# A change to a kernel

A Trainium2 kernel in raw Bass. Each change is traced through the code before it is run; then its result is given, and at the end why.

## The inputs

From the reference program:

~~~python
D_MODEL = 2048
BATCH = 1
SEQ = 128
DEPTH = 2
DEC_BATCH = 1
DEC_SEQ = 512
PAST_LEN = 128
GRID_W = 64
HEAD_DIM = 128
ATT_HEADS = 8
ATT_KV_HEADS = 2
ATT_WIDTH = ATT_HEADS * HEAD_DIM
KV_WIDTH = ATT_KV_HEADS * HEAD_DIM
CONV_WIDTH = D_MODEL // 4
GLA_HEADS = 4
GLA_DK = 64
GLA_DV = 128
GLA_KW = GLA_HEADS * GLA_DK
GLA_VW = GLA_HEADS * GLA_DV
GLA_RANK = 16
GLA_TAU = 16.0
GLA_CHUNK = 64
Q_BLOCK = 128
ROPE_THETA = 10000.0
EPS = 1e-6
MIX_WIDTH = ATT_WIDTH + CONV_WIDTH + GLA_VW
PROJ_SIZES = (ATT_WIDTH, KV_WIDTH, KV_WIDTH, ATT_WIDTH,
              CONV_WIDTH, CONV_WIDTH, CONV_WIDTH, CONV_WIDTH,
              GLA_KW, GLA_KW, GLA_VW, GLA_VW, 2 * GLA_RANK)
SPLIT_POINTS = tuple(int(s) for s in np.cumsum(PROJ_SIZES)[:-1])
IN_WIDTH = sum(PROJ_SIZES)
kernel_name = "hybrid_diffusion_prefix_trunk_step"
_drawn_inputs = setup_inputs
def setup_inputs(seed: int = 0) -> dict:
    key = jax.random.key(seed)
    ks = jax.random.split(key, 20)
    f32 = jnp.float32
    nrm = lambda k, s: jax.random.normal(k, s, f32)
    return {
        "x_prompt": nrm(ks[0], (BATCH, SEQ, D_MODEL)),
        "x_sample": nrm(ks[1], (DEC_BATCH, DEC_SEQ, D_MODEL)),
        "cache_k": nrm(ks[2], (DEC_BATCH, DEPTH, PAST_LEN, ATT_KV_HEADS, HEAD_DIM)),
        "cache_v": nrm(ks[3], (DEC_BATCH, DEPTH, PAST_LEN, ATT_KV_HEADS, HEAD_DIM)),
        "state_gla": 0.5 * nrm(ks[4], (DEC_BATCH, DEPTH, 2, GLA_HEADS, GLA_DK, GLA_DV)),
        "c": nrm(ks[5], (DEC_BATCH, D_MODEL)),
        "c_ctx": nrm(ks[6], (D_MODEL,)),
        "w_mod": 0.5 * nrm(ks[7], (DEPTH, D_MODEL, 3 * D_MODEL)) * D_MODEL ** -0.5,
        "b_mod": 0.01 * nrm(ks[8], (DEPTH, 3 * D_MODEL)),
        "norm_w": 1.0 + 0.02 * nrm(ks[9], (DEPTH, D_MODEL)),
        "w_in": nrm(ks[10], (DEPTH, D_MODEL, IN_WIDTH)) * D_MODEL ** -0.5,
        "q_norm_w": 1.0 + 0.02 * nrm(ks[11], (DEPTH, HEAD_DIM)),
        "k_norm_w": 1.0 + 0.02 * nrm(ks[12], (DEPTH, HEAD_DIM)),
        "conv_w": nrm(ks[13], (DEPTH, 3, CONV_WIDTH)) * 3 ** -0.5,
        "gla_a_up": nrm(ks[14], (DEPTH, 2, GLA_RANK, GLA_KW)) * GLA_RANK ** -0.5,
        "gla_a_bias": 0.1 * nrm(ks[15], (DEPTH, 2, GLA_KW)),
        "gla_norm_w": 1.0 + 0.02 * nrm(ks[16], (DEPTH, GLA_DV)),
        "w_out": nrm(ks[17], (DEPTH, MIX_WIDTH, D_MODEL)) * MIX_WIDTH ** -0.5,
        "final_norm_w": 1.0 + 0.02 * nrm(ks[18], (D_MODEL,)),
    }
def setup_inputs(seed=0):
    import zlib
    import numpy as np
    out = dict(_drawn_inputs(seed))
    spreads = {}
    factors = {'cache_k': 8.0,
     'cache_v': 8.0,
     'state_gla': 8.0,
     'q_norm_w': 8.0,
     'k_norm_w': 8.516,
     'gla_norm_w': 8.0,
     'final_norm_w': 8.019}
    for name, (base, spread) in spreads.items():
        noise = np.random.default_rng([zlib.crc32(name.encode()), seed]).standard_normal(out[name].shape)
        drawn = base * np.exp(spread * noise) if base else spread * noise
        out[name] = __import__('jax').numpy.asarray(drawn.astype(out[name].dtype))
    for name, factor in factors.items():
        out[name] = (out[name] * factor).astype(out[name].dtype)
    return out
~~~

## The kernel

This version passes the check below. Parts that the changes do not touch are left out, as marked.

~~~python
from contextlib import ExitStack
import numpy as np
import concourse.bass as bass
from concourse import mybir
F32 = mybir.dt.float32
F32R = mybir.dt.float32r
ALU = mybir.AluOpType
ACT = mybir.ActivationFunctionType
AX = mybir.AxisListType
P = 128
SEQ, DEC, PAST = 128, 512, 128
TOK = DEC + SEQ
TT = TOK // P
DEPTH = 2
D = 2048
KT = D // P
HD = 128
HEADS, KVH = 8, 2
GROUP = HEADS // KVH
KEYS = DEC + PAST
CH = 64
NCH = TOK // CH
DEC_CH = DEC // CH
GLA_H, DK, DV, RANK = 4, 64, 128, 16
PAIRS = GLA_H // 2
TAU = 16.0
GRID_W = 64
EPS = 1e-6
ATT_W, KV_W, CONV_W, GKW, GVW = HEADS * HD, KVH * HD, D // 4, GLA_H * DK, GLA_H * DV
CONV_T = CONV_W // P
SIZES = [ATT_W, KV_W, KV_W, ATT_W, CONV_W, CONV_W, CONV_W, CONV_W, GKW, GKW, GVW, GVW]
T_AQ, T_AK, T_AV, T_AG, T_CH, T_CB, T_CC, T_CG, T_GQ, T_GK, T_GV, T_GG, T_LR = [
    int(x) // P for x in np.cumsum([0] + SIZES)]
RUNS = [(T_AQ, (T_AG - T_AQ) // 2, False), (T_GQ, (T_GG - T_GQ) // 2, False), (T_AG, (T_CH - T_AG) // 2, True),
        (T_GG, (T_LR - T_GG) // 2, True)]
RUN_PAIRS = sum(n for _, n, _ in RUNS)
IN_PAIRS = RUN_PAIRS + HEADS
FENCES = 4
OUT_PAIRS = KT // 2
HALF_K = KT // 2
assert HEADS == HALF_K
MOD_T = 3 * KT
MOD_N = 512
MOD_CHUNKS = 3 * D // MOD_N
MOD_STEP = MOD_T // RUN_PAIRS
FILL = KT // PAIRS
LR_W = 2 * RANK
R_BMOD, R_NORM, R_Q, R_K = 0, MOD_T, MOD_T + KT, MOD_T + KT + 1
R_CONV = R_K + 1
R_ABIAS = R_CONV + 3 * CONV_T
R_GNORM = R_ABIAS + 2 * PAIRS
ROWS = R_GNORM + 1
HALF = TOK // 2
AT = 512 - HALF
CLAMP = 40.0 * TAU
STATES = DEC_CH + 1 + SEQ // CH + 1
def state_at(z, chunk):
    if chunk < DEC_CH:
        return chunk if z == 0 else DEC_CH - 1 - chunk
    n = chunk - DEC_CH
    return DEC_CH + 1 + (n if z == 0 else SEQ // CH - 1 - n)
STEPS = [(n, DEC_CH - 1 - n) for n in range(DEC_CH - 1)] + [(DEC_CH + n, NCH - 1 - n) for n in range(SEQ // CH)]
NAMES = """gla_lr_in x_part0 x_part1 rows_in x_in consts_in rows_turned vecs_ready head_ready embed_turned x_taken x_squared
# ... lines 64 to 74 left out
SEED = 1
SEEDED = """x_acc x_part0 x_part1 conv_out wmod_used0 wmod_used1 wmod_used2 wmod_used3 split0 split1 mod_half mod_acc
# ... lines 77 to 79 left out
def backbone(nc, io):
    with ExitStack() as ctx:
        def sb(name, shape, dtype=F32, stack=ctx):
            return stack.enter_context(nc.sbuf_tensor(name, shape, dtype))
        s = {name: ctx.enter_context(nc.semaphore(name)) for name in NAMES}
        proj_dram = nc.dram_tensor("proj_scratch", [T_LR + 1, P, TOK], F32)
        x_dram = nc.dram_tensor("x_scratch", [P, KT, TOK], F32)
# ... lines 87 to 90 left out
        vecs = sb("vecs", [P, DEPTH, ROWS])
# ... lines 92 to 94 left out
        mod_raw = sb("mod_raw", [P, DEPTH, MOD_T, 2])
        mod = sb("mod", [P, MOD_T, 2])
# ... lines 97 to 103 left out
        rstd = sb("rstd", [P, TOK])
        r_a = sb("r_a", [P, TOK])
        r_b = sb("r_b", [P, TOK])
        with ExitStack() as proj_space:
            def ps_(name, shape, dtype=F32, stack=proj_space):
                return sb(name, shape, dtype, stack)
# ... lines 110 to 112 left out
                def mx(name, shape, dtype=F32, stack=mixers):
                    return sb(name, shape, dtype, stack)
# ... lines 115 to 158 left out
        psP = [ctx.enter_context(nc.psum_tensor(f"psP{i}", [P, 1024], F32)) for i in range(2)]
        psT = ctx.enter_context(nc.psum_tensor("psT", [P, 1024], F32))
        psO = ctx.enter_context(nc.psum_tensor("psO", [P, 1024], F32))
        FIRST, SECOND = IN_PAIRS, IN_PAIRS + OUT_PAIRS
        per_layer = IN_PAIRS + 2 * OUT_PAIRS
        block = ctx.enter_context(nc.Block())
        def fence(eng, n):
            eng.drain().then_inc(s["phase_over"], 1)
            eng.wait_ge(s["phase_over"], 4 * n)
        @block.sync
        def _(sp):
# ... lines 170 to 187 left out
            def weight_pair(w, first, i, occ):
                for slot in range(2):
                    sp.wait_ge(s[f"split{slot}"], occ + i + SEED)
                    sp.dma_start(raw[slot][:], w[:, :, bass.ds((i * 2 + slot) * P + first * P, P)])\
                        .then_inc(s[f"raw_in{slot}"], 16)
# ... lines 193 to 197 left out
                    sp.dma_start(wmod[q][:], wm[:, q * KT // 4:(q + 1) * KT // 4, bass.ds(i * MOD_N, MOD_N)])\
                        .then_inc(s[f"wmod_in{q}"], 16)
            def mod_weights(l, u):
                nxt = io["w_mod"][l + 1].rearrange("(k p) n -> p k n", p=P)
                for hf, used in enumerate(("mod_half", "mod_acc")):
                    sp.wait_ge(s[used], u + l * RUN_PAIRS + SEED)
                    sp.dma_start(mraw[hf][:], nxt[:, hf * KT // 2:(hf + 1) * KT // 2, bass.ds(u * MOD_STEP * P, MOD_STEP * P)])\
                        .then_inc(s[f"mraw_in{hf}"], 16)
            for l in range(DEPTH):
                occ = l * per_layer
                w_in = io["w_in"][l].rearrange("(k p) n -> p k n", p=P)
                if l > 0:
                    weight_pair(w_in, 0, 0, occ)
                sp.wait_ge(s["phase_over"], 4 * (FENCES * l + 1))
                sp.dma_start(x_dram[:], xf[:]).then_inc(s["x_saved"], 16)
                if l + 1 < DEPTH:
                    mod_weights(l, 0)
                before = 0
                for run, (first, pairs, _) in enumerate(RUNS):
                    with sp.Fori(int(run == 0), pairs) as i:
                        weight_pair(w_in, first, i, occ + before)
                        if l + 1 < DEPTH:
                            mod_weights(l, i + before)
                    before += pairs
                sp.wait_ge(s["split0"], occ + RUN_PAIRS + SEED)
                sp.dma_start(raw[0][:, :, 0:LR_W], w_in[:, :, T_LR * P:T_LR * P + LR_W]).then_inc(s["lr_in"], 16)
                sp.wait_ge(s["phase_over"], 4 * (FENCES * l + 2))
# ... lines 225 to 248 left out
                def half_weights(half, j, i, base):
                    sp.wait_ge(s[f"split{j % 2}"], occ + base + i + SEED)
                    sp.dma_start(raw[j % 2][:, 0:HALF_K, :], w_out[:, half * HALF_K:(half + 1) * HALF_K,
                                                                   bass.ds(i * (2 * P) + j % 2 * P, P)])\
                        .then_inc(s[f"raw_in{j % 2}"], 16)
                def old_x(j, i):
                    sp.dma_start(old[j % 2][:], x_dram[:, bass.ds(i * 2 + j % 2, 1), :].rearrange("p a t -> p (a t)"))\
                        .then_inc(s[f"old_in{j % 2}"], 16)
                def conv_in(j):
                    sp.wait_ge(s["conv_out"], 2 * (j + l * CONV_T) + SEED)
                    for m, first in enumerate((T_CH, T_CB, T_CC)):
                        sp.dma_start(cin[:, m, :], proj_dram[j + first]).then_inc(s["conv_in"], 16)
                def fill_in(j):
                    if j >= 2:
                        half_weights(0, j, j // 2, FIRST)
                    sp.wait_ge(s[f"x_part{j % 2}"], 16 * (l * OUT_PAIRS + j // 2) + SEED)
                    old_x(j, j // 2)
# ... lines 266 to 320 left out
        def _(pe):
            def spread(out, lhsT, rhs, start=True, stop=True):
                pe.matmul(out[:, 0:512], lhsT, rhs[:, 0:512], start=start, stop=stop)
                return pe.matmul(out[:, 512:TOK], lhsT, rhs[:, 512:TOK], start=start, stop=stop)
# ... lines 325 to 373 left out
            def pair(i, occ, operand=None, done=0):
                for slot in range(2):
                    pe.wait_ge(s[f"split{slot}"], i + occ + 1 + SEED)
                    pe.wait_ge(s[f"taken{slot}"], i + occ + SEED)
                    project(slot, operand if slot == 0 else None, done).then_inc(s[f"tile_done{slot}"], 1)
            def project_quarter(slot, quarter, n):
# ... lines 380 to 389 left out
                if quarter == 3:
                    mm.then_inc(s[f"tile_done{slot}"], 1)
            def half_tile(j, out, n, done, waits=None):
                slot, at = j % 2, j // 2 % 2 * HALF_K
                pe.wait_ge(s[f"split{slot}"], n + 1 + SEED)
                pe.wait_ge(s[done[0]], done[1])
                for k in range(HALF_K):
                    if waits is not None and k % 2 == 0:
                        pe.wait_ge(s["mix_split"], waits + k + 2)
                    for w, x in ((high, operand_high), (high, operand_low), (low, operand_high)):
                        for half in range(2):
                            mm = pe.matmul(out[:, AT + half * HALF:AT + (half + 1) * HALF], w[slot][:, at + k, :],
                                           x[:, k, half * HALF:(half + 1) * HALF],
                                           start=(k == 0 and w is high and x is operand_high),
                                           stop=(k == HALF_K - 1 and w is low))
                mm.then_inc(s[f"tile_done{slot}"], 1)
            def mod_sums(l, u):
                pe.wait_ge(s["mod_acc"], u + l * RUN_PAIRS + 1 + SEED)
                pe.wait_ge(s["mod_taken"], u + l * RUN_PAIRS + MOD_CHUNKS // 2 + SEED)
                for n in range(MOD_STEP):
                    for v in range(2):
                        mm = pe.matmul(psT[:, 2 * n + v:2 * n + v + 1], macc[:, v, n * P:(n + 1) * P],
                                       ones[:, 0:1], start=True, stop=True)
                mm.then_inc(s["mod_summed"], 1)
            for l in range(DEPTH):
                occ = l * per_layer
                fence(pe, FENCES * l + 1)
                spread(psO, ones[:], sq_sum).then_inc(s["stat_summed"], 1)
                pair(0, occ, "x_split", KT * l)
                if l + 1 < DEPTH:
                    mod_sums(l, 0)
                before = 0
                for run, (first, pairs, _) in enumerate(RUNS):
                    with pe.Fori(int(run == 0), pairs) as i:
                        pair(i, occ + before)
                        if l + 1 < DEPTH:
                            mod_sums(l, i + before)
                    before += pairs
                pe.wait_ge(s["lr_split"], 2 * l + 2)
                pe.wait_ge(s["taken0"], occ + RUN_PAIRS + SEED)
                project(0).then_inc(s["lr_done"], 1)
                fence(pe, FENCES * l + 2)
                with pe.Fori(0, KVH) as g:
# ... lines 433 to 435 left out
                    pe.wait_ge(s["gated"], hd0 + SEED)
                    spread(psO, ones[:], ksq).then_inc(s["k_stat"], 1)
                    pe.wait_ge(s["k_normed"], kv + 1 + SEED)
                    pe.matmul(psO[:, 0:DEC], rotate[:], kn[:, 0:DEC], start=True, stop=True).then_inc(s["k_rot"], 1)
                    pe.wait_ge(s["v_in"], kv * 16 + 16)
                    pe.wait_ge(s["ck_in"], kv * 16 + 16)
# ... lines 442 to 450 left out
                        def score(i):
                            pe.wait_ge(s["probs_made"], hd * TT + i + SEED)
                            if i < TT - 1:
                                q = qr[:, i * P:(i + 1) * P]
                                pe.matmul(psP[1][:, 0:512], q, keys[:, 0:512], start=True, stop=True)
                                mm = pe.matmul(psP[1][:, 512:KEYS], q, keys[:, 512:KEYS], start=True, stop=True)
                            else:
                                mm = pe.matmul(psP[1][:, 0:SEQ], qw[:, DEC:TOK], keys[:, KEYS:KEYS + SEQ],
                                               start=True, stop=True)
                            mm.then_inc(s["scored"], 1)
                        def turn(i):
                            pe.wait_ge(s["probs_scaled"], hd * TT + i + 1)
                            pe.wait_ge(s["pt_copied"], hd * TT + i + SEED)
                            for j in range(KEYS // P if i < TT - 1 else 1):
                                mm = pe.transpose(psT[:, j * P:(j + 1) * P], probs[i % 2][:, j * P:(j + 1) * P], ident[:])
                            mm.then_inc(s["prob_turned"], 1)
# ... lines 467 to 495 left out
                with pe.Fori(0, PAIRS) as pr:
                    gp = pr + l * PAIRS
                    def fill(*tiles):
                        for f in tiles:
                            n = pr * (FILL // 2) + (f // 2 + occ + FIRST)
                            half_tile(f, psO, n, (f"taken{1 - f % 2}", n + f % 2 + SEED), l * KT if f == 0 else None)
                    fill(0, 1)
                    pe.wait_ge(s["gla_lr_in"], gp * 16 * 3 + 16 * 3)
                    pe.wait_ge(s["g_out"], gp * 2 + SEED)
                    for z in range(2):
                        spread(psP[z], aup[:, z, :], lr).then_inc(s["g_logit"], 1)
                    pe.wait_ge(s["gla_in"], gp * 16 * 6 + 16 * 6)
                    for hh in range(2):
                        pe.wait_ge(s["g_tok"], gp * 4 + hh + SEED)
                        for i in range(TT):
                            mm = pe.transpose(psT[:, i * P:(i + 1) * P], gv[:, hh, i * P:(i + 1) * P], ident[:])
# ... lines 512 to 524 left out
                                               start=True, stop=True)
                        mm.then_inc(s["g_att"], 1)
                    pe.wait_ge(s["g_hat"], gp * 4 + 4)
                    for z in range(2):
                        pe.wait_ge(s["g_tok"], gp * 4 + 2 + z + SEED)
                        for i in range(TT):
                            mm = pe.transpose(psT[:, i * P:(i + 1) * P], gm[:, z, i * P:(i + 1) * P], ident[:])
                        mm.then_inc(s["g_turned"], 1)
                    pe.wait_ge(s["g_tok"], gp * 4 + 4 + SEED)
                    pe.wait_ge(s["g_masked"], gp * TT + TT)
                    for n, (fwd, bwd) in enumerate(STEPS):
# ... lines 536 to 581 left out
        def _(act):
# ... lines 583 to 595 left out
            with act.Fori(0, MOD_CHUNKS // 2) as i:
# ... lines 597 to 601 left out
                act.activation(mod_raw[:, 0, bass.ds(i * (2 * MOD_N // P), 2 * MOD_N // P), :].rearrange("p a b -> p (a b)"),
                               psO[:, 0:4 * MOD_N // P], ACT.Copy).then_inc(s["mod_taken"], 1)
            def ln_exp(src, tmp, out, ready, n, ln_sem, exp_sem):
                act.wait_ge(s[ready], n + (SEED if ready in SEEDED else 0))
                act.activation(tmp, src, ACT.Ln).then_inc(s[ln_sem], 1)
                act.wait_ge(s[ln_sem], n)
                act.activation(out, tmp, ACT.Exp, scale=-0.5).then_inc(s[exp_sem], 1)
            for l in range(DEPTH):
                occ = l * per_layer
                fence(act, FENCES * l + 1)
                ln_exp(r_a[:], rstd[:], r_b[:], "stat_var", l + 1, "stat_ln", "stat_exp")
                act.wait_ge(s["mod_ready"], l + 1)
                with act.Fori(0, KT // 2) as i:
                    for slot in range(2):
                        act.wait_ge(s[f"scaled{slot}"], i + l * KT // 2 + 1)
# ... lines 617 to 626 left out
                for run, (first, pairs, gate) in enumerate(RUNS):
                    with act.Fori(0, pairs) as i:
                        for slot in range(2):
                            act.wait_ge(s[f"stored{slot}"], i * 16 + (before + l * IN_PAIRS) * 16 + SEED)
                            act.wait_ge(s[f"tile_done{slot}"], i + occ + before + 1 + SEED)
                            act.activation(stage[slot][:], psP[slot][:, AT:AT + TOK], ACT.Silu if gate else ACT.Copy)\
                                .then_inc(s[f"taken{slot}"], 1)
                            act.wait_ge(s[f"taken{slot}"], i + occ + before + 1 + SEED)
                            act.dma_start(proj_dram[bass.ds(i * 2 + (slot + first), 1)].rearrange("a p t -> p (a t)"),
                                          stage[slot][:]).then_inc(s[f"stored{slot}"], 16)
                        if l + 1 < DEPTH:
                            act.wait_ge(s["mod_summed"], i + before + l * RUN_PAIRS + 1 + SEED)
                            act.activation(mod_raw[:, l + 1, bass.ds((i + before) * MOD_STEP, MOD_STEP), :].rearrange("p a b -> p (a b)"),
                                           psT[:, 0:2 * MOD_STEP], ACT.Copy).then_inc(s["mod_taken"], 1)
                    before += pairs
                for slot in range(2):
                    act.wait_ge(s[f"stored{slot}"], 16 * (IN_PAIRS * l + RUN_PAIRS) + SEED)
                act.wait_ge(s["lr_done"], l + 1)
                act.activation(stage[0][0:LR_W, :], psP[0][0:LR_W, AT:AT + TOK], ACT.Copy).then_inc(s["lr_taken"], 1)
                act.wait_ge(s["lr_taken"], l + 1)
                act.dma_start(proj_dram[T_LR, 0:LR_W, :], stage[0][0:LR_W, :]).then_inc(s["lr_stored"], 16)
# ... lines 648 to 676 left out
                        def prob(i):
                            width = KEYS if i < TT - 1 else SEQ
                            act.wait_ge(s["nm_ready"], hd * TT + i + 1)
                            act.wait_ge(s["prob_turned"], hd * TT + max(i - 1, 0) + SEED)
                            act.activation(probs[i % 2][:, 0:width], psP[1][:, 0:width], ACT.Exp,
                                           bias=nm[:, i:i + 1], scale=qs[:, i:i + 1], accum_out=sums[:, i:i + 1])\
                                .then_inc(s["probs_made"], 1)
                        def take(i):
                            act.wait_ge(s["prob_turned"], hd * TT + i + 1 + SEED)
                            if i < TT - 1:
                                act.activation(probs_t[:, :, i * P:(i + 1) * P],
                                               psT[:, 0:KEYS].rearrange("p (a b) -> p a b", b=P), ACT.Copy)\
                                    .then_inc(s["pt_copied"], 1)
                            else:
                                act.activation(probs_p[:], psT[:, 0:P], ACT.Copy).then_inc(s["pt_copied"], 1)
                        def take_tile(slot):
                            n = g * GROUP + h
                            act.wait_ge(s[f"stored{slot}"], n * 16 + (RUN_PAIRS + l * IN_PAIRS) * 16 + SEED)
                            act.wait_ge(s[f"tile_done{slot}"], n + occ + RUN_PAIRS + 1 + SEED)
                            act.activation(stage[slot][:], psP[0][:, AT:AT + TOK], ACT.Copy).then_inc(s[f"taken{slot}"], 1)
                            act.wait_ge(s[f"taken{slot}"], n + occ + RUN_PAIRS + 1 + SEED)
                            act.dma_start(proj_dram[bass.ds(n * 2 + (slot + T_CH), 1)].rearrange("a p t -> p (a t)"),
                                          stage[slot][:]).then_inc(s[f"stored{slot}"], 16)
# ... lines 700 to 718 left out
                    def keep_sum(f):
                        act.wait_ge(s[f"taken{f % 2}"], pr * (FILL // 2) + (f // 2 + occ + FIRST + 1 + SEED))
                        act.dma_start(x_dram[:, bass.ds(pr * FILL + f, 1), :].rearrange("p a t -> p (a t)"), old[f % 2][:])\
                            .then_inc(s[f"x_part{f % 2}"], 16)
# ... lines 723 to 782 left out
        def _(dve):
# ... lines 784 to 793 left out
            def refine(out, v, r0, tmp, exp_sem, n, step_sem, base, scale=None):
                dve.wait_ge(s[exp_sem], n)
                dve.scalar_tensor_tensor(tmp, r0, -0.5, r0, ALU.mult, ALU.mult).then_inc(s[step_sem], 1)
                dve.wait_ge(s[step_sem], base + 1)
                dve.tensor_tensor(tmp, tmp, v, ALU.mult).then_inc(s[step_sem], 1)
                dve.wait_ge(s[step_sem], base + 2)
                return dve.scalar_tensor_tensor(out, tmp, 1.5, r0, ALU.add, ALU.mult)
            def split(slot, i, occ, whole):
                dve.wait_ge(s[f"raw_in{slot}"], (i + occ) * 16 + 16)
                dve.wait_ge(s[f"tile_done{slot}"], i + occ + SEED)
                dve.tensor_copy(high[slot][:], raw[slot][:]).then_inc(s[f"high{slot}"], 1)
                dve.wait_ge(s[f"high{slot}"], i + whole + 1)
                dve.tensor_tensor(low[slot][:], raw[slot][:], high[slot][:].bitcast(F32), ALU.subtract)\
                    .then_inc(s[f"split{slot}"], 1)
            def split_quarter(slot, quarter, n, quarters):
                if quarter == 0:
                    dve.wait_ge(s[f"raw_in{slot}"], n * 16 + 16)
                    dve.wait_ge(s[f"tile_done{slot}"], n + SEED)
                part = slice(quarter * KT // 4, (quarter + 1) * KT // 4)
                dve.tensor_copy(high[slot][:, part], raw[slot][:, part]).then_inc(s[f"high_quarter{slot}"], 1)
                dve.wait_ge(s[f"high_quarter{slot}"], quarters * 4 + quarter + 1)
                m = dve.tensor_tensor(low[slot][:, part], raw[slot][:, part], high[slot][:, part].bitcast(F32), ALU.subtract)
                if quarter == 3:
                    m.then_inc(s[f"split{slot}"], 1)
            def split_half(j, n, whole):
                slot, part = j % 2, slice(j // 2 % 2 * HALF_K, (j // 2 % 2 + 1) * HALF_K)
                dve.wait_ge(s[f"raw_in{slot}"], n * 16 + 16)
                dve.wait_ge(s[f"tile_done{slot}"], n - 1 + SEED)
                dve.tensor_copy(high[slot][:, part], raw[slot][:, 0:HALF_K]).then_inc(s[f"high{slot}"], 1)
                dve.wait_ge(s[f"high{slot}"], whole + 1)
                dve.tensor_tensor(low[slot][:, part], raw[slot][:, 0:HALF_K], high[slot][:, part].bitcast(F32),
                                  ALU.subtract).then_inc(s[f"split{slot}"], 1)
            def mix_low(at):
                with dve.Fori(0, HALF_K) as k:
                    dve.wait_ge(s["mix_high"], k + (at + 1))
                    dve.tensor_tensor(operand_low[:, bass.ds(k, 1), :], xf[:, bass.ds(k + at % KT, 1), :],
                                      operand_high[:, bass.ds(k, 1), :].bitcast(F32), ALU.subtract)\
                        .then_inc(s["mix_split"], 1)
            def add_product(dst, product, j, tile, n, loaded):
                slot = j % 2
                dve.wait_ge(s[f"tile_done{slot}"], n + 1 + SEED)
                dve.wait_ge(s[f"old_in{slot}"], loaded * 16 + 16)
                for v, part in ((0, slice(0, DEC)), (1, slice(DEC, TOK))):
                    m = dve.scalar_tensor_tensor(dst(part), product[:, AT:AT + TOK][:, part],
                                                 mod[:, bass.ds(tile + 2 * KT, 1), v:v + 1].rearrange("p a b -> p (a b)"),
                                                 old[slot][:, part], ALU.mult, ALU.add)
                m.then_inc(s[f"taken{slot}"], 1)
            def mod_tiles(u):
                dve.wait_ge(s["mod_summed"], u + SEED)
                for n in range(KT):
                    hf, k = n // (KT // 2), n % (KT // 2)
                    if k == 0:
                        dve.wait_ge(s[f"mraw_in{hf}"], u * 16 + 16)
                    for v in range(2):
                        c = cond[:, n, v:v + 1]
                        if n == 0:
                            m = dve.tensor_scalar(macc[:, v, :], mraw[hf][:, k, :], c, None, ALU.mult)
                        else:
                            if v == 0:
                                dve.wait_ge(s["mod_step0"], u * (KT - 1) + n + SEED)
                            elif n == KT // 2:
                                dve.wait_ge(s["mod_half"], u + 1 + SEED)
                            else:
                                dve.wait_ge(s["mod_step1"], u * (KT - 2) + (n if n < KT // 2 else n - 1) + SEED)
                            m = dve.scalar_tensor_tensor(macc[:, v, :], mraw[hf][:, k, :], c,
                                                         macc[:, v, :], ALU.mult, ALU.add)
                        if v == 0 and n < KT - 1:
                            m.then_inc(s["mod_step0"], 1)
                        elif v == 1 and n == KT // 2 - 1:
                            m.then_inc(s["mod_half"], 1)
                        elif v == 1 and n == KT - 1:
                            m.then_inc(s["mod_acc"], 1)
                        elif v == 1:
                            m.then_inc(s["mod_step1"], 1)
            for l in range(DEPTH):
# ... lines 869 to 871 left out
                fence(dve, FENCES * l + 1)
                dve.wait_ge(s["mod_taken"], MOD_CHUNKS // 2 + l * RUN_PAIRS + SEED)
                dve.wait_ge(s["vecs_ready"], DEPTH)
                dve.tensor_tensor(mod[:], mod_raw[:, l], vecs[:, l, R_BMOD:R_BMOD + MOD_T].unsqueeze(2)
                                  .to_broadcast([P, MOD_T, 2]), ALU.add).then_inc(s["mod_added"], 1)
                dve.wait_ge(s["mod_added"], l + 1)
                dve.scalar_tensor_tensor(mod_a[:], mod[:, KT:2 * KT, :], 1.0, vecs[:, l, R_NORM:R_NORM + KT].unsqueeze(2)
                                         .to_broadcast([P, KT, 2]), ALU.add, ALU.mult).then_inc(s["mod_ready"], 1)
                dve.wait_ge(s["stat_summed"], l + 1)
                dve.tensor_scalar(r_a[:], psO[:, 0:TOK], 1.0 / D, EPS, ALU.mult, ALU.add).then_inc(s["stat_var"], 1)
                refine(rstd[:], r_a[:], r_b[:], sq_sum[:], "stat_exp", l + 1, "stat_rs", 3 * l)\
                    .then_inc(s["stat_rs"], 1)
# ... lines 884 to 893 left out
                                          x_high[:, bass.ds(i * 2 + slot, 1), :].rearrange("p a b -> p (a b)").bitcast(F32),
                                          ALU.subtract).then_inc(s["x_split"], 1)
                split(1, 0, occ, whole)
                if l + 1 < DEPTH:
                    mod_tiles(l * RUN_PAIRS)
                before = 0
                for run, (first, pairs, _) in enumerate(RUNS):
                    with dve.Fori(int(run == 0), pairs) as i:
                        for slot in range(2):
                            split(slot, i, occ + before, whole + before)
                        if l + 1 < DEPTH:
                            mod_tiles(i + (before + l * RUN_PAIRS))
                    before += pairs
                dve.wait_ge(s["lr_in"], 16 * (l + 1))
                dve.wait_ge(s["tile_done0"], occ + RUN_PAIRS + SEED)
                dve.tensor_copy(high[0][:, :, 0:LR_W], raw[0][:, :, 0:LR_W]).then_inc(s["lr_split"], 1)
                dve.wait_ge(s["lr_split"], 2 * l + 1)
# ... lines 911 to 917 left out
                with dve.Fori(0, KVH) as g:
                    kv = g + l * KVH
                    hd0 = g * GROUP + l * HEADS
                    dve.wait_ge(s["k_stat"], kv + 1 + SEED)
                    dve.tensor_scalar(r_a[:], psO[:, 0:TOK], 1.0 / HD, EPS, ALU.mult, ALU.add).then_inc(s["k_var"], 1)
                    refine(rstd[:], r_a[:], r_b[:], ksq[:], "k_exp", kv + 1, "k_n", kv * 3).then_inc(s["k_n"], 1)
                    dve.wait_ge(s["k_n"], kv * 3 + 3)
# ... lines 925 to 934 left out
                    with dve.Fori(0, GROUP) as h:
# ... lines 936 to 953 left out
                        def row_max(i):
                            width = KEYS if i < TT - 1 else SEQ
                            dve.wait_ge(s["scored"], hd * TT + i + 1)
                            dve.tensor_reduce(mx_[:, i:i + 1], psP[1][:, 0:width], AX.X, ALU.max)\
                                .then_inc(s["max_step"], 1)
                            dve.wait_ge(s["max_step"], hd * TT + i + 1)
                            dve.tensor_scalar(nm[:, i:i + 1], mx_[:, i:i + 1], qs[:, i:i + 1], -1.0, ALU.mult, ALU.mult)\
                                .then_inc(s["nm_ready"], 1)
                        def scale_probs(i):
                            width = KEYS if i < TT - 1 else SEQ
                            dve.wait_ge(s["probs_made"], hd * TT + i + 1 + SEED)
                            dve.reciprocal(inv[:, i:i + 1], sums[:, i:i + 1]).then_inc(s["inv_ready"], 1)
                            dve.wait_ge(s["inv_ready"], hd * TT + i + 1)
                            dve.tensor_scalar(probs[i % 2][:, 0:width], probs[i % 2][:, 0:width], inv[:, i:i + 1], None,
                                              ALU.mult).then_inc(s["probs_scaled"], 1)
# ... lines 969 to 978 left out
                        dve.tensor_tensor(xf[:, bass.ds(g * GROUP + h, 1), :].rearrange("p a b -> p (a b)"),
                                          psO[:, 0:TOK], ag[:], ALU.mult).then_inc(s["gated"], 1)
                fence(dve, FENCES * l + 3)
                dve.memset(aup[:], 0.0).then_inc(s["aup_clear"], 1)
                mix_low(l * KT)
                with dve.Fori(0, PAIRS) as pr:
                    gp = pr + l * PAIRS
                    def split_fill(*tiles):
                        for f in tiles:
                            i = pr * (FILL // 2) + f // 2
                            split_half(f, i + (occ + FIRST), i + (whole + RUN_PAIRS))
                    def add_fill(f):
                        i = pr * (FILL // 2) + f // 2
                        add_product(lambda part: old[f % 2][:, part], psO, f, pr * FILL + f, i + (occ + FIRST),
                                    i + l * KT)
                    split_fill(1)
                    add_fill(0)
                    split_fill(2)
                    add_fill(1)
                    dve.wait_ge(s["g_z"], gp * 2 + 2)
                    dve.tensor_scalar(gm[:], gz[:], 0.0, None, ALU.min).then_inc(s["g_min"], 1)
                    dve.wait_ge(s["g_min"], gp + 1)
                    dve.scalar_tensor_tensor(gz[:].rearrange("p a b -> p (a b)"), gm[:].rearrange("p a b -> p (a b)"), 2.0,
# ... lines 1002 to 1070 left out
                                m.then_inc(s["g_state"], 1)
                    split_fill(7)
                    add_fill(5)
                    for hh in range(2):
                        n = gp * 2 + hh
                        dve.wait_ge(s["g_ostat"], n + 1)
                        dve.tensor_scalar(r_a[:], psT[:, 0:TOK], 1.0 / DV, EPS, ALU.mult, ALU.add).then_inc(s["g_ovar"], 1)
                        refine(rstd[:], r_a[:], r_b[:], sq_sum[:], "g_oexp", n + 1, "g_on", n * 3).then_inc(s["g_on"], 1)
                        dve.wait_ge(s["g_on"], n * 3 + 3)
                        dve.scalar_tensor_tensor(stage[hh][:], psP[hh][:, 0:TOK], vecs[:, l, R_GNORM:R_GNORM + 1], rstd[:],
                                                 ALU.mult, ALU.mult).then_inc(s["g_normed"], 1)
                        dve.wait_ge(s["g_normed"], n + 1)
                        dve.tensor_tensor(xf[:, bass.ds(pr * 2 + (KT - GLA_H + hh), 1), :].rearrange("p a b -> p (a b)"),
                                          stage[hh][:], gg[:, hh, :], ALU.mult).then_inc(s["g_out"], 1)
                        add_fill(6 + hh)
                    split_fill(8)
                fence(dve, FENCES * l + 4)
                mix_low(l * KT + HALF_K)
                def finish(i, last=False):
                    for f in range(4):
                        if not (last and f == 3):
                            after = i * 2 + (f + 1) // 2
                            split_half(f + 1, after + (occ + SECOND), after + (whole + RUN_PAIRS + OUT_PAIRS))
                        add_product(lambda part: xf[:, bass.ds(i * 4 + f, 1), part].rearrange("p a b -> p (a b)"),
                                    psP[f % 2], f, i * 4 + f, i * 2 + (f // 2 + occ + SECOND),
                                    i * 2 + (f // 2 + l * KT + OUT_PAIRS))
# ... lines 1097 to 1128 left out
                    def tap(t, dst):
                        return pool.tensor_tensor(dst, cu[:, t:t + TOK + 1],
                                                  vecs[:, l, bass.ds(j + (R_CONV + t * CONV_T), 1)]
                                                  .to_broadcast([P, TOK + 1]), ALU.mult)
# ... lines 1133 to 1155 left out
_INS = ["x_prompt", "x_sample", "cache_k", "cache_v", "state_gla", "c", "c_ctx", "w_mod", "b_mod", "norm_w", "w_in",
        "q_norm_w", "k_norm_w", "conv_w", "gla_a_up", "gla_a_bias", "gla_norm_w", "w_out", "final_norm_w"]
_OUTS = {"y_prompt": (1, SEQ, D), "y_sample": (1, DEC, D), "new_k": (1, DEPTH, SEQ, KVH, HD),
# ... lines 1159 to 1182 left out
def kernel(**inputs):
# ... lines 1184 to 1186 left out
    arrays, io = {}, {}
    given = {name: np.ascontiguousarray(inputs[name]) for name in _INS}
    given.update(tables())
    for name, a in given.items():
        arrays[f"in_{name}_dram"] = a
        io[name] = nc.dram_tensor(f"in_{name}_dram", a.shape, mybir.dt.from_np(a.dtype), kind="ExternalInput").ap()
    for name, shape in _OUTS.items():
        io[name] = nc.dram_tensor(f"out_{name}_dram", shape, F32, kind="ExternalOutput").ap()
# ... lines 1195 to 1198 left out
~~~

## The check

Each version is built for the chip and then run in the instruction-level simulator with its race detector on. The run must end, and the outputs must be finite and agree with the reference within bounds. A version can fail by a data race, a semaphore race, a deadlock, NaN or inf, wrong values, a read of memory that it has not written, or a refusal by the build. The simulator fills memory that was never written with NaN and refuses most reads of bytes that still belong to an earlier tile.

## Change 1, to the kernel above

~~~diff
--- before.py
+++ after.py
@@ -41,8 +41,11 @@
 assert HEADS == HALF_K
 MOD_T = 3 * KT
 MOD_N = 512
-MOD_CHUNKS = 3 * D // MOD_N
-MOD_STEP = MOD_T // RUN_PAIRS
+MOD_CHUNKS = 2 * D // MOD_N
+GATE_STEP, NEXT_STEP = KT // RUN_PAIRS, 2 * KT // RUN_PAIRS
+MOD_STEP = GATE_STEP + NEXT_STEP
+def mod_step(l):
+    return MOD_STEP if l + 1 < DEPTH else GATE_STEP
 FILL = KT // PAIRS
 LR_W = 2 * RANK
 R_BMOD, R_NORM, R_Q, R_K = 0, MOD_T, MOD_T + KT, MOD_T + KT + 1
@@ -162,6 +165,8 @@
         FIRST, SECOND = IN_PAIRS, IN_PAIRS + OUT_PAIRS
         per_layer = IN_PAIRS + 2 * OUT_PAIRS
         block = ctx.enter_context(nc.Block())
+        def fill_place(f):
+            return psT if f in (1, 3, 7) else psO
         def fence(eng, n):
             eng.drain().then_inc(s["phase_over"], 1)
             eng.wait_ge(s["phase_over"], 4 * n)
@@ -198,11 +203,16 @@
                     sp.dma_start(wmod[q][:], wm[:, q * KT // 4:(q + 1) * KT // 4, bass.ds(i * MOD_N, MOD_N)])\
                         .then_inc(s[f"wmod_in{q}"], 16)
             def mod_weights(l, u):
-                nxt = io["w_mod"][l + 1].rearrange("(k p) n -> p k n", p=P)
+                own = io["w_mod"][l].rearrange("(k p) n -> p k n", p=P)
                 for hf, used in enumerate(("mod_half", "mod_acc")):
+                    part = slice(hf * KT // 2, (hf + 1) * KT // 2)
                     sp.wait_ge(s[used], u + l * RUN_PAIRS + SEED)
-                    sp.dma_start(mraw[hf][:], nxt[:, hf * KT // 2:(hf + 1) * KT // 2, bass.ds(u * MOD_STEP * P, MOD_STEP * P)])\
+                    sp.dma_start(mraw[hf][:, :, 0:GATE_STEP * P], own[:, part, bass.ds(u * (GATE_STEP * P) + 2 * D, GATE_STEP * P)])\
                         .then_inc(s[f"mraw_in{hf}"], 16)
+                    if l + 1 < DEPTH:
+                        nxt = io["w_mod"][l + 1].rearrange("(k p) n -> p k n", p=P)
+                        sp.dma_start(mraw[hf][:, :, GATE_STEP * P:], nxt[:, part, bass.ds(u * (NEXT_STEP * P), NEXT_STEP * P)])\
+                            .then_inc(s[f"mraw_in{hf}"], 16)
             for l in range(DEPTH):
                 occ = l * per_layer
                 w_in = io["w_in"][l].rearrange("(k p) n -> p k n", p=P)
@@ -210,14 +220,12 @@
                     weight_pair(w_in, 0, 0, occ)
                 sp.wait_ge(s["phase_over"], 4 * (FENCES * l + 1))
                 sp.dma_start(x_dram[:], xf[:]).then_inc(s["x_saved"], 16)
-                if l + 1 < DEPTH:
-                    mod_weights(l, 0)
+                mod_weights(l, 0)
                 before = 0
                 for run, (first, pairs, _) in enumerate(RUNS):
                     with sp.Fori(int(run == 0), pairs) as i:
                         weight_pair(w_in, first, i, occ + before)
-                        if l + 1 < DEPTH:
-                            mod_weights(l, i + before)
+                        mod_weights(l, i + before)
                     before += pairs
                 sp.wait_ge(s["split0"], occ + RUN_PAIRS + SEED)
                 sp.dma_start(raw[0][:, :, 0:LR_W], w_in[:, :, T_LR * P:T_LR * P + LR_W]).then_inc(s["lr_in"], 16)
@@ -406,7 +414,7 @@
             def mod_sums(l, u):
                 pe.wait_ge(s["mod_acc"], u + l * RUN_PAIRS + 1 + SEED)
                 pe.wait_ge(s["mod_taken"], u + l * RUN_PAIRS + MOD_CHUNKS // 2 + SEED)
-                for n in range(MOD_STEP):
+                for n in range(mod_step(l)):
                     for v in range(2):
                         mm = pe.matmul(psT[:, 2 * n + v:2 * n + v + 1], macc[:, v, n * P:(n + 1) * P],
                                        ones[:, 0:1], start=True, stop=True)
@@ -416,14 +424,12 @@
                 fence(pe, FENCES * l + 1)
                 spread(psO, ones[:], sq_sum).then_inc(s["stat_summed"], 1)
                 pair(0, occ, "x_split", KT * l)
-                if l + 1 < DEPTH:
-                    mod_sums(l, 0)
+                mod_sums(l, 0)
                 before = 0
                 for run, (first, pairs, _) in enumerate(RUNS):
                     with pe.Fori(int(run == 0), pairs) as i:
                         pair(i, occ + before)
-                        if l + 1 < DEPTH:
-                            mod_sums(l, i + before)
+                        mod_sums(l, i + before)
                     before += pairs
                 pe.wait_ge(s["lr_split"], 2 * l + 2)
                 pe.wait_ge(s["taken0"], occ + RUN_PAIRS + SEED)
@@ -498,12 +504,19 @@
                     def fill(*tiles):
                         for f in tiles:
                             n = pr * (FILL // 2) + (f // 2 + occ + FIRST)
-                            half_tile(f, psO, n, (f"taken{1 - f % 2}", n + f % 2 + SEED), l * KT if f == 0 else None)
+                            if f == 3:
+                                pe.wait_ge(s["g_tok"], gp * 4 + 2 + SEED)
+                            if f == 7:
+                                pe.wait_ge(s["g_ovar"], gp * 2 + 2 + SEED)
+                            done = {5: ("taken0", n + 1 + SEED), 6: ("taken1", n + SEED)}
+                            half_tile(f, fill_place(f), n, done.get(f, (f"taken{f % 2}", n + SEED)),
+                                      l * KT if f == 0 else None)
                     fill(0, 1)
                     pe.wait_ge(s["gla_lr_in"], gp * 16 * 3 + 16 * 3)
                     pe.wait_ge(s["g_out"], gp * 2 + SEED)
                     for z in range(2):
                         spread(psP[z], aup[:, z, :], lr).then_inc(s["g_logit"], 1)
+                    pe.wait_ge(s["taken1"], pr * (FILL // 2) + (occ + FIRST + 1 + SEED))
                     pe.wait_ge(s["gla_in"], gp * 16 * 6 + 16 * 6)
                     for hh in range(2):
                         pe.wait_ge(s["g_tok"], gp * 4 + hh + SEED)
@@ -525,6 +538,7 @@
                                                start=True, stop=True)
                         mm.then_inc(s["g_att"], 1)
                     pe.wait_ge(s["g_hat"], gp * 4 + 4)
+                    pe.wait_ge(s["taken1"], pr * (FILL // 2) + (occ + FIRST + 2 + SEED))
                     for z in range(2):
                         pe.wait_ge(s["g_tok"], gp * 4 + 2 + z + SEED)
                         for i in range(TT):
@@ -610,7 +624,7 @@
                 occ = l * per_layer
                 fence(act, FENCES * l + 1)
                 ln_exp(r_a[:], rstd[:], r_b[:], "stat_var", l + 1, "stat_ln", "stat_exp")
-                act.wait_ge(s["mod_ready"], l + 1)
+                act.wait_ge(s["mod_ready"], 2 * l + 1)
                 with act.Fori(0, KT // 2) as i:
                     for slot in range(2):
                         act.wait_ge(s[f"scaled{slot}"], i + l * KT // 2 + 1)
@@ -634,10 +648,13 @@
                             act.wait_ge(s[f"taken{slot}"], i + occ + before + 1 + SEED)
                             act.dma_start(proj_dram[bass.ds(i * 2 + (slot + first), 1)].rearrange("a p t -> p (a t)"),
                                           stage[slot][:]).then_inc(s[f"stored{slot}"], 16)
+                        act.wait_ge(s["mod_summed"], i + before + l * RUN_PAIRS + 1 + SEED)
+                        m = act.activation(mod_raw[:, l, bass.ds((i + before) * GATE_STEP + 2 * KT, GATE_STEP), :]
+                                           .rearrange("p a b -> p (a b)"), psT[:, 0:2 * GATE_STEP], ACT.Copy)
                         if l + 1 < DEPTH:
-                            act.wait_ge(s["mod_summed"], i + before + l * RUN_PAIRS + 1 + SEED)
-                            act.activation(mod_raw[:, l + 1, bass.ds((i + before) * MOD_STEP, MOD_STEP), :].rearrange("p a b -> p (a b)"),
-                                           psT[:, 0:2 * MOD_STEP], ACT.Copy).then_inc(s["mod_taken"], 1)
+                            m = act.activation(mod_raw[:, l + 1, bass.ds((i + before) * NEXT_STEP, NEXT_STEP), :]
+                                               .rearrange("p a b -> p (a b)"), psT[:, 2 * GATE_STEP:2 * MOD_STEP], ACT.Copy)
+                        m.then_inc(s["mod_taken"], 1)
                     before += pairs
                 for slot in range(2):
                     act.wait_ge(s[f"stored{slot}"], 16 * (IN_PAIRS * l + RUN_PAIRS) + SEED)
@@ -838,16 +855,18 @@
                                                  mod[:, bass.ds(tile + 2 * KT, 1), v:v + 1].rearrange("p a b -> p (a b)"),
                                                  old[slot][:, part], ALU.mult, ALU.add)
                 m.then_inc(s[f"taken{slot}"], 1)
-            def mod_tiles(u):
+            def mod_tiles(l, i):
+                u, width = i + l * RUN_PAIRS, mod_step(l) * P
                 dve.wait_ge(s["mod_summed"], u + SEED)
                 for n in range(KT):
                     hf, k = n // (KT // 2), n % (KT // 2)
                     if k == 0:
-                        dve.wait_ge(s[f"mraw_in{hf}"], u * 16 + 16)
+                        loads = 2 if l + 1 < DEPTH else 1
+                        dve.wait_ge(s[f"mraw_in{hf}"], i * (16 * loads) + (l * RUN_PAIRS * 32 + 16 * loads))
                     for v in range(2):
                         c = cond[:, n, v:v + 1]
                         if n == 0:
-                            m = dve.tensor_scalar(macc[:, v, :], mraw[hf][:, k, :], c, None, ALU.mult)
+                            m = dve.tensor_scalar(macc[:, v, 0:width], mraw[hf][:, k, 0:width], c, None, ALU.mult)
                         else:
                             if v == 0:
                                 dve.wait_ge(s["mod_step0"], u * (KT - 1) + n + SEED)
@@ -855,8 +874,8 @@
                                 dve.wait_ge(s["mod_half"], u + 1 + SEED)
                             else:
                                 dve.wait_ge(s["mod_step1"], u * (KT - 2) + (n if n < KT // 2 else n - 1) + SEED)
-                            m = dve.scalar_tensor_tensor(macc[:, v, :], mraw[hf][:, k, :], c,
-                                                         macc[:, v, :], ALU.mult, ALU.add)
+                            m = dve.scalar_tensor_tensor(macc[:, v, 0:width], mraw[hf][:, k, 0:width], c,
+                                                         macc[:, v, 0:width], ALU.mult, ALU.add)
                         if v == 0 and n < KT - 1:
                             m.then_inc(s["mod_step0"], 1)
                         elif v == 1 and n == KT // 2 - 1:
@@ -872,8 +891,8 @@
                 fence(dve, FENCES * l + 1)
                 dve.wait_ge(s["mod_taken"], MOD_CHUNKS // 2 + l * RUN_PAIRS + SEED)
                 dve.wait_ge(s["vecs_ready"], DEPTH)
-                dve.tensor_tensor(mod[:], mod_raw[:, l], vecs[:, l, R_BMOD:R_BMOD + MOD_T].unsqueeze(2)
-                                  .to_broadcast([P, MOD_T, 2]), ALU.add).then_inc(s["mod_added"], 1)
+                dve.tensor_tensor(mod[:, 0:2 * KT], mod_raw[:, l, 0:2 * KT], vecs[:, l, R_BMOD:R_BMOD + 2 * KT].unsqueeze(2)
+                                  .to_broadcast([P, 2 * KT, 2]), ALU.add).then_inc(s["mod_added"], 1)
                 dve.wait_ge(s["mod_added"], l + 1)
                 dve.scalar_tensor_tensor(mod_a[:], mod[:, KT:2 * KT, :], 1.0, vecs[:, l, R_NORM:R_NORM + KT].unsqueeze(2)
                                          .to_broadcast([P, KT, 2]), ALU.add, ALU.mult).then_inc(s["mod_ready"], 1)
@@ -894,15 +913,13 @@
                                           x_high[:, bass.ds(i * 2 + slot, 1), :].rearrange("p a b -> p (a b)").bitcast(F32),
                                           ALU.subtract).then_inc(s["x_split"], 1)
                 split(1, 0, occ, whole)
-                if l + 1 < DEPTH:
-                    mod_tiles(l * RUN_PAIRS)
+                mod_tiles(l, 0)
                 before = 0
                 for run, (first, pairs, _) in enumerate(RUNS):
                     with dve.Fori(int(run == 0), pairs) as i:
                         for slot in range(2):
                             split(slot, i, occ + before, whole + before)
-                        if l + 1 < DEPTH:
-                            mod_tiles(i + (before + l * RUN_PAIRS))
+                        mod_tiles(l, i + before)
                     before += pairs
                 dve.wait_ge(s["lr_in"], 16 * (l + 1))
                 dve.wait_ge(s["tile_done0"], occ + RUN_PAIRS + SEED)
@@ -980,7 +997,11 @@
                                           psO[:, 0:TOK], ag[:], ALU.mult).then_inc(s["gated"], 1)
                 fence(dve, FENCES * l + 3)
                 dve.memset(aup[:], 0.0).then_inc(s["aup_clear"], 1)
+                dve.wait_ge(s["mod_taken"], MOD_CHUNKS // 2 + (l + 1) * RUN_PAIRS + SEED)
+                dve.tensor_tensor(mod[:, 2 * KT:], mod_raw[:, l, 2 * KT:], vecs[:, l, R_BMOD + 2 * KT:R_BMOD + MOD_T]
+                                  .unsqueeze(2).to_broadcast([P, KT, 2]), ALU.add).then_inc(s["mod_ready"], 1)
                 mix_low(l * KT)
+                dve.wait_ge(s["mod_ready"], 2 * l + 2)
                 with dve.Fori(0, PAIRS) as pr:
                     gp = pr + l * PAIRS
                     def split_fill(*tiles):
@@ -989,7 +1010,7 @@
                             split_half(f, i + (occ + FIRST), i + (whole + RUN_PAIRS))
                     def add_fill(f):
                         i = pr * (FILL // 2) + f // 2
-                        add_product(lambda part: old[f % 2][:, part], psO, f, pr * FILL + f, i + (occ + FIRST),
+                        add_product(lambda part: old[f % 2][:, part], fill_place(f), f, pr * FILL + f, i + (occ + FIRST),
                                     i + l * KT)
                     split_fill(1)
                     add_fill(0)
@@ -1071,12 +1092,16 @@
                                 m.then_inc(s["g_state"], 1)
                     split_fill(7)
                     add_fill(5)
+                    def spread_taken(hh):
+                        dve.wait_ge(s["g_ostat"], gp * 2 + hh + 1)
+                        dve.tensor_scalar(r_a[:], psT[:, 0:TOK], 1.0 / DV, EPS, ALU.mult, ALU.add).then_inc(s["g_ovar"], 1)
+                    spread_taken(0)
                     for hh in range(2):
                         n = gp * 2 + hh
-                        dve.wait_ge(s["g_ostat"], n + 1)
-                        dve.tensor_scalar(r_a[:], psT[:, 0:TOK], 1.0 / DV, EPS, ALU.mult, ALU.add).then_inc(s["g_ovar"], 1)
                         refine(rstd[:], r_a[:], r_b[:], sq_sum[:], "g_oexp", n + 1, "g_on", n * 3).then_inc(s["g_on"], 1)
                         dve.wait_ge(s["g_on"], n * 3 + 3)
+                        if hh == 0:
+                            spread_taken(1)
                         dve.scalar_tensor_tensor(stage[hh][:], psP[hh][:, 0:TOK], vecs[:, l, R_GNORM:R_GNORM + 1], rstd[:],
                                                  ALU.mult, ALU.mult).then_inc(s["g_normed"], 1)
                         dve.wait_ge(s["g_normed"], n + 1)
~~~

### Trace

1. Inventory, in diff order.
 - Constants: `MOD_CHUNKS`, `GATE_STEP`, `NEXT_STEP`, `MOD_STEP`, `mod_step`.
 - `fill_place`: fills 1, 3, 7 go to `psT`, the rest to `psO`.
 - SP `mod_weights`: own-layer gate columns plus next-layer columns into `mraw`, `mraw_in`; called in both layers.
 - PE `mod_sums`: width by layer, both layers. PE `fill`: new done table, waits on `g_tok`, `g_ovar`; two `taken1` waits.
 - ACT: `mod_ready` target 2l+1; two copies from `psT` into `mod_raw`.
 - DVE: `mod_tiles` widths and counts; `mod` built in two parts; `fill_place` in `add_fill`; `spread_taken` moves the `r_a` write and `g_ovar`.

2. Constants. Tile starts are 0, 8, 10, 12, 20, 24, 28, 32, 36, 38, 40, 44, 48. `RUNS` has 6, 4, 4, 2 pairs, so `RUN_PAIRS` = 16. `GATE_STEP` = 1, `NEXT_STEP` = 2, `MOD_STEP` = 3 as before. `MOD_CHUNKS` = 8; the ACT prologue makes 4 trips of 8 tiles, tiles 0 to 31 of `mod_raw[:, 0]`. Who fills 32 to 47? The new ACT copy at `(i + before) + 32`, u = 0..15. Layer 1's tiles 0 to 31 come from `(i + before) * 2`, u = 0, 7, 15 giving 0-1, 14-15, 30-31. Coverage is exact.

3. `mraw` loads. Layer 0, u = 0: two DMAs per half, 32 counts, wait 32; u = 7: wait 256; u = 15: wait 512. Layer 1: one DMA; u = 0 waits 512 + 16 = 528; last 768. Could a mixture meet a wait? Each pair of loads is issued only after `mod_half` or `mod_acc` of the preceding trip, and the target is the whole issued count. The gate source begins at column 4096 and ends at 6144; the next-layer source ends at 4096. Both are in bounds.

4. DVE chain at layer 1. `mod_step0` gains 15 per trip, `mod_step1` 14, `mod_half` and `mod_acc` 1, and u continues at 16, which fits the formulas. Layer 1 works on columns 0:128 of `macc`, all written at n = 0 first. PE then writes `psT` columns 0 and 1 only, and ACT reads 0:2. In layer 0 columns 0:2 are the gate and 2:6 the next layer, as ACT reads them.

5. `mod_taken`: seed 1, prologue 4, 16 per layer. The DVE wait before the gate add is 4 + 16 + 1 = 21 in layer 0 and 37 in layer 1, exactly the totals. PE's u = 0 in layer 1 waits 21, already reached. The slot-reuse loop closes without a cycle: taken u, sums u+1, tiles u+2 each look backward.

6. `mod_ready` now rises at each layer start and after fence 3: 1, 2, 3, 4. ACT waits 1 and 3, DVE waits 2 and 4. Is the gate read before it exists? `add_product` first runs after the `mod_ready` wait for 2l+2. The shapes [P, 16, 2] match rows 32:48 of `vecs`. Closed.

7. Fills in `psO`: 0, 2, 4, 5, 6. With base = pr·4 + occ + FIRST, fill 2 waits `taken0` for fill 0, fill 4 for fill 2, fill 5 waits `taken0` at base+3 (fill 4), fill 6 waits `taken1` at base+3 (fill 5), and the next trip's fill 0 waits for fill 6. Each earlier read is covered.

8. Fills in `psT`, columns 192 to 831, so both banks. Fill 1 waits for the former fill 7, and the value transposes wait `taken1` at base+1. DVE reaches `add_fill(1)` before its `g_z` wait, so no cycle arises there. Fill 3 waits `g_tok` at gp·4+2, both value-tile copies, and the `gm` transposes wait for fill 3 to be taken. Fill 3's position and its DVE partner are left out; the added wait is consistent with it preceding the `gm` transposes.

9. Fill 7 needs both statistic sums read out of `psT`: `g_ovar` ≥ gp·2+2. To release it before `add_fill(6)`, the DVE read of sum 1 was moved forward. Does `r_a` survive? `refine` of head 0 has completed (`g_on` ≥ n·3+3) before `spread_taken(1)` writes `r_a`, and its last step needed `g_oexp`, so ACT's logarithm is past too. `r_a` is safe.

10. What else does `g_ovar` release? Formerly DVE ran, in order, the head-0 `stage[0]` product reading `rstd[:]`, the `g_normed` wait, the gate product, `add_fill(6)`, and only then the head-1 variance with `g_ovar`. Now `if hh == 0: spread_taken(1)` increments `g_ovar` before
 `scalar_tensor_tensor(stage[hh][:], psP[hh][:, 0:TOK], ..., rstd[:], ...)`.
 `ln_exp` on ACT waits only for `s[ready]`, then writes `tmp` by `ACT.Ln`. Its printed use is `ln_exp(r_a[:], rstd[:], r_b[:], "stat_var", ...)`: the temporary is `rstd`, paired with `refine(rstd[:], r_a[:], r_b[:], sq_sum[:], ...)`. The GLA `refine` has the same four operands with `g_oexp`; its matching `ln_exp` call on ACT is left out.

11. Trial of pr = 0, layer 0. `g_on` = 3, `rstd` holds head 0's factor. DVE increments `g_ovar` to its second value, then starts the `stage[0]` product over 640 columns. With the same scratch operand, ACT sees `g_ovar` and writes the logarithm of head 1's variance into `rstd`. Could another wait hold ACT? A wait on `g_normed` inside ACT before the logarithm would, but the old order made such a wait unnecessary. If it stood before head 1's squares instead, DVE would wait on `g_ostat` for ever. No printed line orders the two accesses. The Trainium skill's architecture overview says engines run in parallel unless a semaphore stands between them, so DVE queue order does not protect `rstd` from ACT.

12. Other effects of the move. `r_b` is rewritten by ACT after `g_on`, safe. `sq_sum` for head 1 must follow `refine` of head 0, which also finished. PE can issue sum 1 once head 0's `g_ovar` is in, unless its left-out order puts fill 7 first.

13. Weighing. The modulation rewrite counts out exactly, and the PSUM handovers close on the printed lines. The one access that loses its order is head 0's read of `rstd` against head 1's logarithm on ACT, released too early by `g_ovar`. It rests on the unprinted scratch operand being `rstd`, as the printed sibling has it. The forecast is an unordered SBUF write and read, with a pass if the left-out call uses another buffer or an extra wait.

Verdict before the run: it fails with a data race (chance of passing: 37 in 100).

### Result

The version failed with a data race.

~~~text
RaceCondition: Single-core race (core 0)
WRITE(rstd) without proper synchronization with prior op READ(rstd) which is DVE instruction #1144, but this WRITE is only synchronized with DVE instructions through #1143.
Prior Instruction I-9559 : DVE TensorScalarPtr out=[dt.float32@stage0_set:[[640, 128], [1, 640]]] in=[dt.float32@psP0_set:[[1024, 128], [1, 640]], dt.float32@vecs_set+82:[[166, 128], [1, 1]], dt.float32@rstd_set:[[640, 128], [1, 640]]] op0=AluOpType.mult reverse0=False op1=AluOpType.mult reverse1=False apply_transpose=False is_tensor_scalar_addr=False is_scalar_tensor_tensor=True is_tensor_tensor_scan=False negate_second_output=False  update:S[g_normed]++1
Current Instruction I-7221 : ACT Activation wait:S[g_ovar]>=R[Activation_tmp_7218] out=[dt.float32@rstd_set:[[640, 128], [1, 640]]] in=[dt.float32@r_a_set:[[640, 128], [1, 640]], 0, 1, 0] func=ActivationFunctionType.Ln  update:S[g_oln]++1
~~~

## Trying a fix

Steps 10 and 11 found it: DVE instruction #1144 reads `rstd`, while ACT's logarithm, released by `g_ovar`, is ordered only through #1143. The repair moves `spread_taken(1)` behind head 0's product and its `g_normed` wait, yet before `add_fill(6)`, so fill 7 keeps its early release.

~~~diff
--- before.py
+++ after.py
@@ -1101,6 +1101,4 @@
                         refine(rstd[:], r_a[:], r_b[:], sq_sum[:], "g_oexp", n + 1, "g_on", n * 3).then_inc(s["g_on"], 1)
                         dve.wait_ge(s["g_on"], n * 3 + 3)
-                        if hh == 0:
-                            spread_taken(1)
                         dve.scalar_tensor_tensor(stage[hh][:], psP[hh][:, 0:TOK], vecs[:, l, R_GNORM:R_GNORM + 1], rstd[:],
                                                  ALU.mult, ALU.mult).then_inc(s["g_normed"], 1)
@@ -1108,4 +1106,6 @@
                         dve.tensor_tensor(xf[:, bass.ds(pr * 2 + (KT - GLA_H + hh), 1), :].rearrange("p a b -> p (a b)"),
                                           stage[hh][:], gg[:, hh, :], ALU.mult).then_inc(s["g_out"], 1)
+                        if hh == 0:
+                            spread_taken(1)
                         add_fill(6 + hh)
                     split_fill(8)
~~~

DVE now sees `g_normed` before the instruction that raises `g_ovar` a second time, so head 0's read of `rstd` is complete when ACT writes it. The counts stay the same, and PE's fill 7 is still released before `add_fill(6)`. What remains is a fault later in the run, in a left-out line or in the next trip's use of `psT`, that this race hid; the printed handovers make that the smaller chance. Chance of passing: 86 in 100.

The patched version passed the check.

The run confirms that the race is gone and the whole version passes; it was not run on a chip. The patch cures the fault, since head 1's increment of `g_ovar` now comes after the wait on `g_normed` that shows head 0's product complete. It gives up reading head 1's sum ahead of head 0's product and gate product. Directly after the `g_normed` wait, before the gate product, would order the read of `rstd` as well. Fill 7's release still precedes `add_fill(6)`.

## Why change 1 failed

The rule follows from the code and the message: an increment that comes before a read cannot show that the read has finished. Before the change, the `g_normed` wait, the gate product and `add_fill(6)` all stood ahead of head 1's `g_ovar` increment, which therefore implied that the read of `rstd` had finished. A chip could mix head 1's logarithm into head 0's scale; whether its timing would expose this was not run.

The trace in hindsight. Step 10 decided it, and step 11 followed the increment to the overwrite of `rstd`. Recounted and found right: 16 pairs, load waits 32, 256, 512, 528 and 768, `mod_taken` totals 21 and 37, the fill handovers through `taken0` and `taken1`, and `psT` columns 192 to 831.

Steps 10 and 11 inferred the scratch operand of the left-out GLA `ln_exp` call from its printed sibling, and the message settles it. Step 8 on fill 3's position and step 12 on `sq_sum` and the order of sum 1 rested on left-out lines; the patched version keeps the fill scheme and passes the check.

To carry over. When an instruction that increments a semaphore is moved earlier on its engine, list every access it moves ahead of. Check whether what the semaphore releases on the waiting engine overwrites a buffer that one of them reads, or reads or overwrites a buffer that one of them writes, with nothing else to order the two. Include scratch operands, and not only the buffer the moved instruction writes.
